# A change to a kernel

A Trainium2 kernel in raw Bass. Each change is traced through the code before it is run; then its result is given, and at the end why.

## The inputs

From the reference program:

~~~python
D_MODEL = 1024
BATCH = 1
SEQ = 512
DEPTH = 2
N_EVEN = (DEPTH + 1) // 2
N_ODD = DEPTH // 2
D_PLE = 256
EPS = 1e-6
CONV_GROUPS = 8
CONV_GROUP_DIM = 64
CONV_DIM = CONV_GROUPS * CONV_GROUP_DIM
CONV_WIDTH = 3
GMLP_HEADS = 8
GMLP_HEAD_DIM = 64
GMLP_DIM = GMLP_HEADS * GMLP_HEAD_DIM
GMLP_CHUNK = 128
EVEN_IN = 3 * CONV_DIM + 2 * GMLP_DIM
EVEN_MIX = CONV_DIM + GMLP_DIM
MLA_HEADS = 8
MLA_NOPE = 64
MLA_ROPE = 32
MLA_V = 64
MLA_QK = MLA_NOPE + MLA_ROPE
Q_LORA = 384
KV_LORA = 256
ROPE_THETA = 10000.0
ATTN_BLOCK = 128
MLSTM_HEADS = 4
MLSTM_QK = 64
MLSTM_V = 128
MLSTM_CHUNK = 64
ODD_IN = Q_LORA + KV_LORA + MLA_ROPE + 2 * MLSTM_HEADS * MLSTM_QK + 2 * MLSTM_HEADS * MLSTM_V + 2 * MLSTM_HEADS
ODD_MIX = MLA_HEADS * MLA_V + MLSTM_HEADS * MLSTM_V
D_FF = -(-8 * D_MODEL // (3 * 256)) * 256
DEPTH_2 = 1
GLA_HEADS = 4
GLA_DK_HEAD = 64
GLA_DV_HEAD = 128
GLA_DK = GLA_HEADS * GLA_DK_HEAD
GLA_DV = GLA_HEADS * GLA_DV_HEAD
GLA_GATE_RANK = 16
GLA_GATE_TAU = 16.0
def setup_inputs(seed=0):
    out = dict(first_inputs(seed))
    for name, value in second_inputs(seed + 1).items():
        if name != "x":
            out[name + "_2"] = value
    return out
def setup_inputs(seed=0):
    import zlib
    import numpy as np
    out = dict(_drawn_inputs(seed))
    spreads = {}
    factors = {'g_ple': 3.712,
     'ev_g_v': 3.423,
     'od_g_qa': 8.0,
     'od_g_kva': 7.628,
     'od_g_q': 8.0,
     'od_g_k': 8.0,
     'od_g_mh': 17.177,
     'gla_b_gate_2': 4.566,
     'gla_norm_2': 29.222,
     'swa_sinks_2': 64.0,
     'ffn_conv_b_2': 24.192,
     'norm_mix_pre_2': 3.241,
     'norm_mix_post_2': 6.798,
     'norm_ffn_pre_2': 4.791,
     'norm_ffn_post_2': 7.002,
     'gla_w_gate_up_2': 2.787,
     'pool_scale_2': 8.0,
     'w_branch_swa_2': 3.461}
    for name, (base, spread) in spreads.items():
        noise = np.random.default_rng([zlib.crc32(name.encode()), seed]).standard_normal(out[name].shape)
        drawn = base * np.exp(spread * noise) if base else spread * noise
        out[name] = __import__('jax').numpy.asarray(drawn.astype(out[name].dtype))
    for name, factor in factors.items():
        out[name] = (out[name] * factor).astype(out[name].dtype)
    return out
~~~

## The kernel

This version passes the check below. Parts that the changes do not touch are left out, as marked.

~~~python
from contextlib import ExitStack
import concourse.bass as bass
from concourse import mybir
F32 = mybir.dt.float32
F32R = mybir.dt.float32r
I32 = mybir.dt.int32
BF16 = mybir.dt.bfloat16
U32 = mybir.dt.uint32
ALU = mybir.AluOpType
ACT = mybir.ActivationFunctionType
AX_X = mybir.AxisListType.X
P = 128
T = 512
NT = T // P
D = 1024
# ... lines 16 to 20 left out
SLOTS = 4
# ... lines 22 to 24 left out
SLOT = 9 * P
DOWN = (8, 7, 7)
BANKS = 4
# ... lines 28 to 65 left out
COLS = {}
# ... lines 67 to 84 left out
    base = {}
    for name, units, outs, works in STAGES:
        base[name] = (u, g, m)
# ... lines 88 to 91 left out
        self.banks, self.full, self.done = banks, full, done
    def bank(self, n):
        return self.banks[n % BANKS]
    def wait_full(self, eng, n, more=0):
        eng.wait_ge(self.full[n % BANKS], more + n // BANKS + 1)
    def wait_done(self, eng, n, more=0):
        eng.wait_ge(self.done[n % BANKS], more + n // BANKS + 1)
# ... lines 99 to 103 left out
        self.eng, self.sem, self.n = eng, sem, 0
    def did(self, ins):
        ins.then_inc(self.sem, 1)
        self.n = self.n + 1
    def settle(self):
        self.eng.wait_ge(self.sem, self.n)
# ... lines 110 to 222 left out
def build(nc, a, out):
    base, n_units = stage_bases()
    with ExitStack() as ctx:
        def sb(name, shape, dt=F32):
            return ctx.enter_context(nc.sbuf_tensor("s_" + name, shape, dt))
        def sem(name):
            return ctx.enter_context(nc.semaphore(name))
# ... lines 230 to 233 left out
        ring = sb("ring", [P, SLOTS, SLOT])
        ring_low = nc.alloc_sbuf_tensor_at("s_ring_low", [P, SLOTS, SLOT], F32R, offset=ring_at)
        ring_high = sb("ring_high", [P, SLOTS, SLOT], F32R)
# ... lines 237 to 243 left out
        tmp = sb("tmp", [P, 4, T])
# ... lines 245 to 251 left out
        ones = sb("ones", [P, P])
# ... lines 253 to 326 left out
        v_m = tmp
# ... lines 328 to 345 left out
        gk, at = region(at, 2, T)
        cum, at = region(at, 2, T)
# ... lines 348 to 350 left out
        near, at = region(at, NT, 512)
# ... lines 352 to 356 left out
        skT, at = region(at, 1, T)
        sv, at = region(at, NT, P)
        svT, at = region(at, T)
# ... lines 360 to 366 stand in the diff
        branch0, at = halves_of("branch0", at, 4)
        sprob, at = region(at, 2, 2, T)
        sprobT, at = region(at, 2, 2, T)
# ... lines 370 to 373 left out
        g_low = tmp[:, 3, :]
        share_rows = tmp[:, 2, :].rearrange("p (a b) -> p a b", a=2)
# ... lines 376 to 410 left out
        def col(name, c=0, n=1):
            return cols[:, COLS[name] + c:COLS[name] + c + n]
# ... lines 413 to 417 left out
        work = Turns([ctx.enter_context(nc.psum_tensor(f"work_bank{i}", [P, 512], F32)) for i in range(BANKS)],
                     sems("work_full", BANKS), sems("work_done", BANKS))
        slot_loaded = sems("slot_loaded", SLOTS)
# ... lines 421 to 461 left out
        angle_ready = sem("angle_ready")
        turned_ready = sem("turned_ready")
# ... lines 464 to 469 stand in the diff
        near_ready = sem("near_ready")
        masks_ready = sem("masks_ready")
# ... lines 472 to 494 left out
        split_ready = sems("split_ready", SLOTS)
        w_high = sem("w_high")
# ... lines 497 to 562 left out
        freed, weights, loads, loaded = [], [], [0] * SLOTS, []
# ... lines 564 to 583 left out
        def unit_size(u):
            array, i = weights[u]
            if array in SIZES:
                return SIZES[array]
            return a[array].shape[2]
# ... lines 589 to 621 left out
        def wait_unit(eng, u, more=0):
            eng.wait_ge(split_ready[u % SLOTS], more + u // SLOTS + 1)
        block = ctx.enter_context(nc.Block())
        @block.sync
        def _(sp):
            for half in range(2):
                cut = slice(512 * half, 512 * half + 512)
                sp.dma_start(ring[:, 0, cut], a["w_even"][16][:, cut]).then_inc(slot_loaded[0] if half else first_loaded, 16)
                sp.dma_start(h[:, half, :], a["x"][:, half, :]).then_inc(x_loaded[half], 16)
            for half in range(2):
                cut = slice(512 * half, 512 * half + 512)
                sp.dma_start(h[:, 2 + half, :], a["x"][:, 2 + half, :]).then_inc(x_loaded[2 + half], 16)
                sp.dma_start(ring[:, 1, cut], a["w_even"][17][:, cut]).then_inc(slot_loaded[1] if half else early_loaded[0], 16)
            sp.dma_start(h[:, 4:6, :], a["x"][:, 4:6, :]).then_inc(x_loaded[4], 16)
            for half in range(2):
                cut = slice(512 * half, 512 * half + 512)
                sp.dma_start(ring[:, 2, cut], a["w_even"][18][:, cut]).then_inc(slot_loaded[2] if half else early_loaded[1], 16)
            sp.dma_start(h[:, 6:8, :], a["x"][:, 6:8, :]).then_inc(x_loaded[5], 16)
            for to, src in pieces(3):
                sp.dma_start(to, src).then_inc(slot_loaded[3], 16)
            for name, units, _, _ in STAGES:
                u0, g, _ = base[name]
                u = max(u0, SLOTS)
# ... lines 645 to 651 left out
                while u < u0 + units:
                    if u - u0 == SLOTS and FFN_UNITS == units:
                        array = weights[u][0]
                        with sp.Fori(1, 2 * FC // SLOTS) as r:
                            for j in range(SLOTS):
                                sp.wait_ge(stream.full[(g + j) % BANKS], r + (g + j) // BANKS)
                                sp.dma_start(ring[:, (u + j) % SLOTS, 0:D].unsqueeze(1),
                                             a[array][bass.ds(SLOTS * r + j, 1)].rearrange("a p n -> p a n")).then_inc(
                                    slot_loaded[(u + j) % SLOTS], 16)
                        u = u0 + 2 * FC
                        continue
                    if u >= SLOTS:
                        sp.wait_ge(*freed[u - SLOTS])
                    for to, src in pieces(u):
                        sp.dma_start(to, src).then_inc(slot_loaded[u % SLOTS], 16)
# ... lines 667 to 670 left out
                                 (h_ended, (DC - LAST_ON_POOL) * i + c - LAST_ON_POOL + 1)))
                    sp.dma_start(out[:, c, half], h[:, c, half]).then_inc(out_stored, 16)
            sp.wait_ge(turned_ready, 1)
# ... lines 674 to 685 stand in the diff
                s = u % SLOTS
                pool.wait_ge(slot_loaded[s], loaded[u])
                w = ring[:, s, 0:32 * DC].rearrange("p (k n) -> p k n", k=DC)
                nc.gpsimd.tensor_tensor(w, w, col("mix_pre", 0, DC).unsqueeze(2).to_broadcast([P, DC, 32]), ALU.mult).then_inc(w_high, 1)
                pool.wait_ge(w_high, u + 1)
                nc.gpsimd.tensor_copy(low_mark[:], ring[:, s, 0:1]).then_inc(split_ready[s], 1)
            def split_in_halves(u):
                s = u % SLOTS
                pool.wait_ge(slot_loaded[s], loaded[u])
                for half in range(2):
                    cut = slice(512 * half, 512 * half + 512)
                    hi = ring_high[:, s, cut]
                    nc.gpsimd.tensor_tensor(hi, ring[:, s, cut], zero[:].to_broadcast([P, 512]), ALU.add).then_inc(*((w_high, 1) if half else (fifth_high, 1)))
                    pool.wait_ge(*((w_high, u + 1) if half else (fifth_high, 1)))
                    nc.gpsimd.tensor_tensor(ring_low[:, s, cut], ring[:, s, cut], hi.bitcast(F32), ALU.subtract).then_inc(
                        *((split_ready[s], 1) if half else (fifth_half, 1)))
# ... lines 702 to 706 left out
                        pool.wait_ge(sums_made, n + c - 1)
                    nc.gpsimd.tensor_tensor(SUMS[stage], last_square(c), SUMS[stage], ALU.add).then_inc(sums_made, 1)
            def split_stage(name, skip=0):
                u0 = base[name][0]
                units = dict((s[0], s[1]) for s in STAGES)[name]
                u = u0 + skip
                while u < u0 + units:
                    first = 1
# ... lines 715 to 727 stand in the diff
                        exponents(u - u0 + 3)
                    if weights[u][0] == "w_low":
                        gain_low(u)
                    else:
                        split(u, unit_size(u))
                    u += 1
            def inter_queries():
                for a in range(2):
                    work.wait_done(pool, TW["inter", a])
                    for e in range(2):
                        work.wait_full(pool, AW["scores", 2 * a + e])
                    nc.gpsimd.tensor_tensor(mq[:, a, P:T], mq[:, a, P:T], inter[:, a, P:T], ALU.mult).then_inc(qi_ready, 1)
            def exponents(n):
                s = 1 << (n - 1)
                c4 = cum.rearrange("p c (n two s) -> p (c n) two s", two=2, s=s)
                e4 = pair[:, n % 2].rearrange("p c (n two s) -> p (c n) two s", two=2, s=s)
                left, right = c4[:, :, 0, :], c4[:, :, 1, :]
                mid = c4[:, :, 0, s - 1:s].to_broadcast([P, T // s, s])
                pool.wait_ge(exponent_ready, 2)
                for q in range(NT):
                    work.wait_full(pool, GW["level", n - 2, q])
                nc.gpsimd.tensor_tensor(e4[:, :, 0, :], mid, left, ALU.subtract)
                nc.gpsimd.tensor_tensor(e4[:, :, 1, :], right, mid, ALU.subtract).then_inc(late_exponent, 1)
# ... lines 751 to 767 left out
            steps.did(nc.gpsimd.memset(ones[:], 1.0))
# ... lines 769 to 771 left out
            pool.wait_ge(slot_loaded[0], 16)
            hi = ring_high[:, 0, 512:D]
            nc.gpsimd.tensor_tensor(hi, ring[:, 0, 512:D], zero[:].to_broadcast([P, 512]), ALU.add).then_inc(w_high, 1)
            pool.wait_ge(w_high, 1)
            nc.gpsimd.tensor_tensor(ring_low[:, 0, 512:D], ring[:, 0, 512:D], hi.bitcast(F32), ALU.subtract).then_inc(split_ready[0], 1)
            for u in (1, 2):
                pool.wait_ge(early_loaded[u - 1], 16)
                hi = ring_high[:, u, 0:512]
                nc.gpsimd.tensor_tensor(hi, ring[:, u, 0:512], zero[:].to_broadcast([P, 512]), ALU.add).then_inc(early_high, 1)
                pool.wait_ge(early_high, u)
                nc.gpsimd.tensor_tensor(ring_low[:, u, 0:512], ring[:, u, 0:512], hi.bitcast(F32), ALU.subtract).then_inc(early_half, 1)
                pool.wait_ge(slot_loaded[u], 16)
                hi = ring_high[:, u, 512:D]
                nc.gpsimd.tensor_tensor(hi, ring[:, u, 512:D], zero[:].to_broadcast([P, 512]), ALU.add).then_inc(w_high, 1)
                pool.wait_ge(w_high, u + 1)
                nc.gpsimd.tensor_tensor(ring_low[:, u, 512:D], ring[:, u, 512:D], hi.bitcast(F32), ALU.subtract).then_inc(split_ready[u], 1)
# ... lines 788 to 811 left out
            for name, units, _, _ in STAGES:
                if name == "odd_out":
                    for u in range(3):
                        split(base[name][0] + u, D)
                    for j in range(2):
                        pool.wait_ge(pair_high_made, j + 1)
                        nc.gpsimd.tensor_tensor(pair_parts[j][:, 0, :], pair_row(j), pair_parts[j][:, 1, :].bitcast(F32),
                                                ALU.subtract).then_inc(pair_low_made, 1)
# ... lines 820 to 837 left out
        def _(pe):
# ... lines 839 to 851 left out
            def row_sum(stage):
                m = base[stage][2]
                pe.wait_ge(sums_made, sums_of(stage) + DC - 1)
                nc.tensor.matmul(work.bank(m)[:], ones[:], SUMS[stage], start=True, stop=True).then_inc(work.full[m % BANKS], 1)
# ... lines 856 to 885 left out
            def features(u, g, n, x=hn_in, order=range(DC)):
                for i in range(n):
                    stream.wait_free(pe, g + i)
                    feature_out(u + i, g + i, x, order)
# ... lines 890 to 924 left out
            def token_part(u, g, i, wait_x=in_order, between=None):
# ... lines 926 to 945 left out
            def token_outs(u, g, wait_x=in_order, after={}, between={}):
                for i in range(4):
                    token_part(u, g, i, wait_x, between.get(i))
# ... lines 949 to 1231 left out
            def chunk_state(c, a):
                m = AW["state", 2 * c + a]
                work.wait_free(pe, m)
                work.wait_done(pe, TW["keys", a])
                if c == 0 and a == 0:
                    for t in range(NT):
                        stream.wait_done(pe, base["odd_tokens"][1] + t)
                    pe.wait_ge(qi_ready, 2)
                for e in range(2):
                    at = c * P + 64 * e
                    mm = nc.tensor.matmul(work.bank(m)[64 * e:64 * e + 64, 0:VX], kw[:, a, at:at + 64], vx[:, c, 2 * a + e, :], start=True,
                                          stop=True)
                mm.then_inc(work.full[m % BANKS], 1)
# ... lines 1245 to 1270 left out
            def mo_half(c, half):
                half_out(base["mla"][0] + c, AG["mo", c], (half,))
# ... lines 1273 to 1286 left out
            def mla():
# ... lines 1288 to 1292 left out
                for n in range(MLA_HEADS):
                    if n == 0:
                        chunk_scores(0)
                        chunk_scores(1)
# ... lines 1297 to 1303 stand in the diff
                        for c in range(2 * n - 4, 2 * n - 2):
# ... lines 1305 to 1310 stand in the diff
                        head_turn(n + 2)
                    head_turned(n)
                pe.wait_ge(hv_ready, NT)
                for h in range(MLSTM_HEADS):
                    turn_chunk("hy", h, hv)
            def odd_out():
# ... lines 1317 to 1328 left out
                features(u + 2, g + 2, 6, odd_y_in, order)
            def low_out(u, g):
                stream.wait_free(pe, g)
                wait_unit(pe, u)
                for k in range(DC):
                    h_ready(pe, "norm_mix2", k)
                    at = 32 * (k % 4)
                    mm = nc.tensor.matmul(stream.bank(g)[at:at + 32, :], ring[:, u % SLOTS, 32 * k:32 * k + 32], h[:, k, :], start=(k < 4),
                                          stop=(k >= 4), tile_position=(0, at))
                mm.then_inc(stream.full[g % BANKS], 1)
            def gla_in():
                u, g, m = base["gla_in"]
                token_outs(u, g, hn_wait("norm_mix2"), {1: lambda: norm_sum("norm_mix2"), 3: lambda: factor_row("norm_mix2")})
                low_out(u + 4, g + 4)
                features(u + 5, g + 5, 1)
# ... lines 1344 to 1350 left out
            def gla():
                u, g, _ = base["gla_in"]
                us, gs, _ = base["swa"]
                for n in range(LEVELS):
                    if n < 4:
                        token_part(u + 9, g + 9, n)
                    else:
                        features(us + n - 4, gs + n - 4, 1)
# ... lines 1359 to 1363 left out
                    for half in range(2):
                        for r in range(2):
                            work.wait_free(pe, GW["level", n, 2 * half + r])
                        for o in range(4):
                            for r in range(2):
                                m = GW["level", n, 2 * half + r]
                                i, c = 2 * half + o // 2, o % 2
                                cut = (slice(64 * r, 64 * r + 64), c, slice(i * P, (i + 1) * P))
                                lhs, rhs = (pair[cut[0], n % 2, c, cut[2]],) * 2 if n else (gk[cut], gq[cut])
# ... lines 1373 to 1375 left out
                features(us + 4, gs + 4, 1)
                pe.wait_ge(far_ready, 1)
                for c in range(2):
                    cuts = [(slice(64 * r, 64 * r + 64), c) for r in range(2)]
# ... lines 1380 to 1389 left out
                    for r in range(2):
                        m = GW["far_b", 2 * c + r]
# ... lines 1392 to 1398 stand in the diff
                pe.wait_ge(near_ready, NT)
                for head in range(GLA_HEADS):
                    work.wait_done(pe, GW["far_b", head])
                    work.wait_done(pe, GW["far_a", head])
                for i in range(NT):
                    m = GW["o", i]
                    work.wait_free(pe, m)
                    for head in range(GLA_HEADS):
                        for j in range(i + 1):
                            w = near[:, i, head * P:(head + 1) * P] if j == i else far[:, head, where[j, i] * P:(where[j, i] + 1) * P]
# ... lines 1409 to 1411 left out
                features(base["pool"][0], base["pool"][1], 1)
                m = GW["sv", 0]
                work.wait_free(pe, m)
                stream.wait_done(pe, gs + 5)
# ... lines 1416 to 1418 left out
            def merge_gate(b, c, halves=(0, 1)):
                half_out(*merge_at(b, "gate", c), halves)
            def half_out(u, g, halves):
                for i in halves:
                    if i == 0:
                        stream.wait_free(pe, g)
                        wait_unit(pe, u)
                    for k in range(4 * i, 4 * i + 4):
                        mm = product(stream.bank(g)[:], weight(u, k * P), lambda p: hn_in(k, p), k == 0, k == DC - 1)
                    if i:
                        mm.then_inc(stream.full[g % BANKS], 1)
# ... lines 1430 to 1461 left out
            def swa():
# ... lines 1463 to 1465 left out
                for n in range(len(SWA_BESIDE) // 2):
# ... lines 1467 to 1487 left out
                    first, second = beside(n)
# ... lines 1489 to 1561 left out
            stream.wait_free(pe, base["convffn"][1])
# ... lines 1563 to 1572 left out
        def _(scalar):
            steps = Steps(scalar, act_steps)
            calls = [0]
            def rsqrt_guess(n, stage=None, t=0, at=0, bank=0):
# ... lines 1577 to 1582 left out
                nc.scalar.activation(rs0[:, t:t + n], ln_ms[:, t:t + n], ACT.Exp, scale=-0.5).then_inc(rs_guessed, 1)
# ... lines 1584 to 1591 left out
            def high(stage, c, may_write=None):
# ... lines 1593 to 1596 left out
                nc.scalar.activation(hn[:, 0, c, :], h[:, c, :], ACT.Copy, scale=col(GAINS[stage], c)).then_inc(hn_high, 1)
                if c >= back:
                    scalar.wait_ge(hn_ready, k + c + 1 - back)
                nc.scalar.activation(gained[:], h[:, c, :], ACT.Copy, scale=col(GAINS[stage], c)).then_inc(hi_made, 1)
# ... lines 1601 to 1613 left out
            def row_scale(stage):
# ... lines 1615 to 1618 left out
                nc.scalar.activation(rstd_row[:], rstd_row[:], ACT.Exp, scale=-0.5).then_inc(row_guessed, 1)
            def post_norm(stage, kept):
                m = base[stage][2]
                work.wait_free(scalar, m)
                for c in range(DC):
# ... lines 1624 to 1626 left out
                    nc.scalar.activation(kept[:, c, :], stream.bank(n)[:], ACT.Copy, scale=col(GAINS[stage], c)).then_inc(
# ... lines 1628 to 1663 left out
            def even_in():
# ... lines 1665 to 1701 left out
                for j in range(4):
# ... lines 1703 to 1705 left out
                    nc.scalar.activation(work.banks[j % 2][:], z_pad[:, j % 2, 2:2 + T], ACT.Copy, scale=col("w_conv", 8 + j)).then_inc(
# ... lines 1707 to 1709 left out
            def ffn(stage):
# ... lines 1711 to 1715 left out
                with scalar.Fori(0, 2 * FC // 4) as i:
                    for b in range(2):
                        n = g + 2 * b
                        scalar.wait_ge(stream.done[n % BANKS], i + n // BANKS + 1)
                        nc.scalar.activation(work.banks[b][:], tmp[:, b, :], ACT.Silu).then_inc(gate_ready, 1)
# ... lines 1721 to 1727 left out
            def ple(stage, next_stage):
# ... lines 1729 to 1739 left out
                for c in range(DC):
# ... lines 1741 to 1744 left out
                    nc.scalar.activation(sigmoids[:], tmp[:, c % 2, :], ACT.Sigmoid).then_inc(gate_ready, 1)
# ... lines 1746 to 1754 left out
            def odd_in():
                g, m = base["odd_in"][1:]
                for c in range(5):
# ... lines 1758 to 1764 left out
                    nc.scalar.activation(lat(c, 0), stream.bank(g + c)[:], ACT.Copy, scale=col("g_qa", c)).then_inc(lat_high, 1)
# ... lines 1766 to 1772 left out
                nc.scalar.activation(work.bank(m + 2)[0:32, :], small[0:32, :], ACT.Identity, bias=b_fi[0:32, :]).then_inc(
# ... lines 1774 to 1781 left out
                nc.scalar.activation(row_r, log_f, ACT.Ln, bias=1.0).then_inc(log_ready, 1)
# ... lines 1783 to 1785 left out
            def odd_tokens():
# ... lines 1787 to 1795 left out
                nc.scalar.activation(exp_m[:], row_cols[:, 16:32], ACT.Exp, scale=-1.0).then_inc(exp_m_ready, 1)
                for h in range(MLSTM_HEADS):
                    m = TW["weights", h]
                    work.wait_full(scalar, m)
                    for c in range(NT):
                        x = nc.scalar.activation(wT[:, h, c * P:(c + 1) * P], work.bank(m)[:, c * P:(c + 1) * P], ACT.Exp,
                                                 bias=row_cols[:, 4 * c + h:4 * c + h + 1])
                    x.then_inc(work.done[m % BANKS], 1)
                for a in range(2):
                    m = TW["inter", a]
                    work.wait_full(scalar, m)
                    for c in range(1, NT):
                        at = 32 + 4 * a + c - 1
                        x = nc.scalar.activation(inter[:, a, c * P:(c + 1) * P], work.bank(m)[:, c * P:(c + 1) * P], ACT.Exp,
                                                 bias=row_cols[:, at:at + 1])
# ... lines 1811 to 1916 left out
            def gla_in():
                g, m = base["gla_in"][1:]
# ... lines 1919 to 1921 left out
                    nc.scalar.activation(gv[:, t, :], stream.bank(g + t)[:], ACT.Copy, scale=rs_col[:, t:t + 1]).then_inc(
                        stream.done[(g + t) % BANKS], 1)
# ... lines 1924 to 1938 stand in the diff
                if n < LEVELS - 2:
                    scalar.wait_ge(*((exponent_ready, n) if n < 3 else (late_exponent, n - 2)))
                    nc.scalar.activation(pair[:, n % 2], pair[:, n % 2], ACT.Exp, scale=1.0 / 16).then_inc(decay_ready, 1)
# ... lines 1942 to 1944 left out
                for sign in range(2):
                    steps.did(nc.scalar.activation(mids[:, 2 * (n % 2) + sign, :, 0:blocks], cum[:, :, s - 1::2 * s], ACT.Copy, scale=(1 - 2 * sign) / 16))
# ... lines 1947 to 1949 left out
                for c in range(2):
                    for b in range(blocks):
                        for half in range(2):
                            at = (2 * b + half) * s
                            x = nc.scalar.activation(pair[:, n % 2, c, at:at + s], cum[:, c, at:at + s], ACT.Exp, scale=(2 * half - 1) / 16,
                                                     bias=mids[:, 2 * (n % 2) + half, c, b:b + 1])
                x.then_inc(decay_ready, 1)
            def take_r():
                for t in range(NT):
                    n = base["gla_in"][1] + 9 + t
# ... lines 1960 to 1962 left out
            def gla():
# ... lines 1964 to 1968 left out
                for c in range(2):
                    for i in range(NT - 1):
                        nc.scalar.activation(kd[:, c, i * P:(i + 1) * P], cum[:, c, i * P:(i + 1) * P], ACT.Exp, scale=-1.0 / 16,
                                             bias=tot16[:, c, i:i + 1])
                    for slot, i in enumerate((1, 3, 2)):
                        nc.scalar.activation(qd[:, c, slot * P:(slot + 1) * P], cum[:, c, i * P:(i + 1) * P], ACT.Exp, scale=1.0 / 16)
                nc.scalar.activation(exp_tot[:], tot16[:], ACT.Exp).then_inc(far_exp, 1)
                scalar.preload_act_table_set("silu_and_others")
                for t in range(NT):
                    stream.wait_done(scalar, base["gla_in"][1] + 9 + t)
# ... lines 1979 to 2029 left out
            def merge_gate(b, c):
                stream.wait_done(scalar, merge_at(b, "gate", c)[1])
                nc.scalar.activation(tmp[:, c % 2, :], tmp[:, c % 2, :], ACT.Tanh, scale=0.5).then_inc(gate_ready, 1)
            def merge():
# ... lines 2034 to 2041 left out
                for i, c in enumerate(POOL_ORDER):
                    n = base["pool_map"][1] + i
                    stream.wait_full(scalar, n)
                    nc.scalar.activation(branch2[:, 0, c, :], stream.bank(n)[:], ACT.Copy, scale=col("pool_scale", c)).then_inc(pool_high, 1)
# ... lines 2046 to 2048 left out
                    else:
                        scalar.wait_ge(merged_made, c + 1)
                        nc.scalar.activation(merged[:, 0, c, :], work.banks[c % 2][:], ACT.Copy, scale=0.5).then_inc(merged_high, 1)
# ... lines 2052 to 2057 stand in the diff
                            c = 2 * i + b + (0 if j == 2 * b else FC)
                            scalar.wait_ge(stream.done[(g + j) % BANKS], i + (g + j) // BANKS + 1)
                            nc.scalar.activation(tmp[:, j, :].unsqueeze(1), work.banks[j][:].unsqueeze(1), ACT.Identity,
                                                 scale=cols[:, bass.ds(c + COLS["cw2"], 1)],
                                                 bias=cols[:, bass.ds(c + COLS["cb"], 1)]).then_inc(conv_started, 1)
                        scalar.wait_ge(conv_ended, 4 * i + 2 * b + 1)
                        nc.scalar.activation(work.banks[2 * b][:], tmp[:, 2 * b, :], ACT.Gelu_apprx_tanh).then_inc(gelu_ready, 1)
# ... lines 2065 to 2092 left out
            gla_in()
# ... lines 2094 to 2102 left out
        def _(dve):
# ... lines 2104 to 2126 left out
            def low(stage, c):
                dve.wait_ge(hi_made, DC * hn_no[stage] + c + 1)
                nc.vector.tensor_tensor(hn[:, 1, c, :], gained_bank(stage, c)[:], hn[:, 0, c, :].bitcast(F32),
                                        ALU.subtract).then_inc(hn_ready, 1)
# ... lines 2131 to 2136 left out
            def norm_scale(stage):
# ... lines 2138 to 2140 left out
                nc.vector.tensor_scalar(ms[:, 0:NT], work.bank(m)[:, 0:NT], 1.0 / D, EPS, ALU.mult, ALU.add).then_inc(ms_ready, 1)
                rsqrt(NT, rs_col, m, m + 1)
            def row_scale(stage):
# ... lines 2144 to 2146 left out
                nc.vector.tensor_scalar(SUMS[stage], work.bank(m)[:], 1.0 / D, EPS, ALU.mult, ALU.add).then_inc(work.done[m % BANKS], 1)
# ... lines 2148 to 2185 left out
            def last_mean(i):
                m, at = base["norm_last"][2] + 2 * i, T // 2 * i
                dve.wait_ge(last_sum, i + 1)
                nc.vector.tensor_scalar(ms[:, HT * i:HT * i + HT], work.bank(m)[:, at:at + HT], 1.0 / D, EPS, ALU.mult, ALU.add).then_inc(ms_ready, 1)
# ... lines 2190 to 2207 left out
            def even_in():
# ... lines 2209 to 2224 left out
                def take_c(j):
# ... lines 2226 to 2228 left out
                    nc.vector.tensor_tensor(tmp[:, j % 2, :], stream.bank(n)[:], r2_row, ALU.mult).then_inc(stream.done[n % BANKS], 1)
                def take_x(j):
# ... lines 2231 to 2233 left out
                    nc.vector.tensor_tensor(z_pad[:, j % 2, 2:2 + T], stream.bank(n)[:], tmp[:, j % 2, :], ALU.mult).then_inc(
# ... lines 2235 to 2251 left out
                for c in range(4):
                    dve.wait_ge(y_high, c + 1)
                    nc.vector.tensor_tensor(y[:, 1, 4 + c, :], work.bank(m + 4 + c)[:], y[:, 0, 4 + c, :].bitcast(F32), ALU.subtract).then_inc(
                        work.done[(m + 4 + c) % BANKS], 1)
                for j in range(4):
# ... lines 2257 to 2270 left out
                    nc.vector.tensor_tensor(y[:, 1, j, :], cv, y[:, 0, j, :].bitcast(F32), ALU.subtract).then_inc(y_ready, 1)
            def ffn(stage):
                g, no = base[stage][1], FFN_NO[stage]
                work.wait_done(dve, base["norm_" + stage][2] + 1)
                with dve.Fori(0, 2 * FC // 4) as i:
                    for b in range(2):
# ... lines 2277 to 2282 left out
                        nc.vector.tensor_tensor(work.banks[2 + b][:], work.banks[b][:], tmp[:, 2 + b, :], ALU.mult).then_inc(product_made, 1)
                        act_low(no, i, b, work.banks[2 + b])
                dve.wait_ge(p_high, no + 1)
                nc.vector.tensor_tensor(p_in[:, 1], p_raw, p_in[:, 0].bitcast(F32), ALU.subtract).then_inc(p_split, 1)
            def act_low(no, i, b, made):
                dve.wait_ge(act_high, FC * no + 2 * i + b + 1)
                hi, lo = (act[:, p, bass.ds(2 * i + b, 1), :] for p in range(2))
                nc.vector.tensor_tensor(lo, made[:].unsqueeze(1), hi.bitcast(F32), ALU.subtract).then_inc(act_ready, 1)
# ... lines 2291 to 2341 left out
            def odd_in():
# ... lines 2343 to 2357 left out
                restart = tmp[0:4, 2, :]
# ... lines 2359 to 2398 left out
                nc.vector.tensor_tensor(p_in[32:64, 0, 0, :], sums[0:32, :], p_in[0:32, 0, 0, :].bitcast(F32), ALU.subtract).then_inc(
# ... lines 2400 to 2451 left out
            def bank_halves(to, m, at):
# ... lines 2453 to 2455 left out
                nc.vector.tensor_tensor(to[at, 1], work.bank(m)[at, :], to[at, 0].bitcast(F32), ALU.subtract).then_inc(
# ... lines 2457 to 2569 left out
            def pair_low(j):
                dve.wait_ge(y_high, 8 + 1 + (1 + MLSTM_HEADS if j == 3 else 0))
                if j < 3:
                    nc.vector.tensor_tensor(y[:, 1, j, :], pair_row(j), y[:, 0, j, :].bitcast(F32), ALU.subtract).then_inc(y_low_made, 1)
                else:
                    m = AW["pair", j]
                    nc.vector.tensor_tensor(y[:, 1, j, :], work.bank(m)[:], y[:, 0, j, :].bitcast(F32), ALU.subtract).then_inc(
                        work.done[m % BANKS], 1)
            def hy_low(h):
                m = AW["hy", h]
                dve.wait_ge(y_high, 8 + 1 + h + 1)
                nc.vector.scalar_tensor_tensor(y[:, 1, 4 + h, :], work.bank(m)[:], half_mh[:, h:h + 1], y[:, 0, 4 + h, :].bitcast(F32),
                                               ALU.mult, ALU.subtract).then_inc(work.done[m % BANKS], 1)
# ... lines 2583 to 2591 left out
            def mla():
# ... lines 2593 to 2627 left out
                for h in range(MLSTM_HEADS):
                    if h + 1 < MLSTM_HEADS:
                        gate_hidden(h + 1)
# ... lines 2631 to 2645 stand in the diff
                cut = lambda x, half: x.rearrange("p c (n two s) -> p (c n) two s", two=2, s=s)[:, :, half, :]
                e = pair[:, n % 2]
                dve.wait_ge(decay_ready, n)
                steps.did(nc.vector.tensor_tensor(cut(e, 0), cut(e, 0), cut(gk, 0), ALU.mult))
                nc.vector.tensor_tensor(cut(e, 1), cut(e, 1), cut(gq, 1), ALU.mult).then_inc(pair_ready, 1)
            def take_rows(to, n, scale=1.0):
                stream.wait_full(dve, n)
                nc.vector.scalar_tensor_tensor(to, stream.bank(n)[0:to.shape[0], :], scale, rstd_row[0:to.shape[0], :], ALU.mult,
                                               ALU.mult).then_inc(stream.done[n % BANKS], 1)
            def take_level(n):
                for q in range(NT):
                    m = GW["level", n, q]
                    work.wait_full(dve, m)
                    acc = near[:, 2 * (q // 2):2 * (q // 2) + 2, :].rearrange("p t (c r b) -> p (t c) r b", c=2, r=2)[:, :, q % 2, :]
# ... lines 2660 to 2663 left out
                        work.wait_done(dve, GW["level", n - 1, q])
                        x = nc.vector.copy_predicated(
                            acc, level_mask[:, n - 1, :].bitcast(U32).unsqueeze(1).to_broadcast([P, 4, P]), o)
# ... lines 2667 to 2694 stand in the diff
                    steps.did(nc.vector.tensor_scalar(tot16[:, c, :], cum[:, c, :].rearrange("p (a b) -> p a b", b=P)[:, :, P - 1],
                                                      1.0 / 16, None, ALU.mult))
                for n in range(3, LEVELS):
# ... lines 2698 to 2702 left out
                for c in range(2):
                    take_rows(sqT[:, c, :], s + c, 64 ** -0.5)
                dve.wait_ge(far_exp, 1)
                for c in range(2):
                    steps.did(nc.vector.tensor_tensor(kd[:, c, 0:3 * P], kd[:, c, 0:3 * P], gk[:, c, 0:3 * P], ALU.mult))
# ... lines 2708 to 2718 left out
                for c in range(2, 4):
                    take_rows(sqT[:, c, :], s + c, 64 ** -0.5)
                for i in range(NT):
                    work.wait_done(dve, GW["level", LEVELS - 1, i])
                for i in range(NT):
                    nc.vector.tensor_copy(stat[:, 60 + i:61 + i], near[:, i, 0:1]).then_inc(near_ready, 1)
                take_rows(skT[:, 0, :], s + 4)
# ... lines 2726 to 2728 left out
                take_rows(svT, s + 5)
# ... lines 2730 to 2749 left out
            def pool_means(n):
# ... lines 2751 to 2765 left out
                nc.vector.tensor_tensor(d[:, 0:w], stat[:, 0:w], v[:, 0:w], ALU.subtract).then_inc(pool_made, 1)
                dve.wait_ge(pool_high, n + 1)
                nc.vector.tensor_tensor(pd[:, 1, c, :], d, pd[:, 0, c, :].bitcast(F32), ALU.subtract).then_inc(pd_ready, 1)
# ... lines 2769 to 2775 left out
            def take_step(n):
# ... lines 2777 to 2785 left out
                nc.vector.tensor_tensor(lo, made, hi.bitcast(F32), ALU.subtract).then_inc(work.done[m % BANKS], 1)
# ... lines 2787 to 2817 left out
            def pool_map():
                for i, c in enumerate(POOL_ORDER):
                    n = base["pool_map"][1] + i
                    dve.wait_ge(pool_high, 4 + i + 1)
                    nc.vector.scalar_tensor_tensor(branch2[:, 1, c, :], stream.bank(n)[:], col("pool_scale", c), branch2[:, 0, c, :].bitcast(F32),
                                                   ALU.mult, ALU.subtract).then_inc(branch_ready, 1)
# ... lines 2824 to 2830 left out
            def merge_branch(b, c):
# ... lines 2832 to 2835 left out
                nc.vector.scalar_tensor_tensor(to, tmp[:, c % 2, :], 1.0, stream.bank(n)[:], ALU.add, ALU.mult).then_inc(
# ... lines 2837 to 2847 left out
                nc.vector.scalar_tensor_tensor(merged[:, 1, c, :], total, 0.5, merged[:, 0, c, :].bitcast(F32), ALU.mult,
                                               ALU.subtract).then_inc(y_ready, 1)
# ... lines 2850 to 2857 left out
            def convffn():
                g, no = base["convffn"][1], FFN_NO["convffn"]
                work.wait_done(dve, base["norm_ffn2"][2] + 1)
                with dve.Fori(0, 2 * FC // 4) as i:
                    for j in range(4):
# ... lines 2863 to 2868 left out
                        nc.vector.scalar_tensor_tensor(tmp[:, j, 1:T], o[:, 0:T - 1], cols[:, bass.ds(c + COLS["cw1"], 1)],
                                                       tmp[:, j, 1:T], ALU.mult, ALU.add).then_inc(dve_steps, 1)
                        dve.wait_ge(dve_steps, steps.n + 4 * i + j + 1)
                        nc.vector.scalar_tensor_tensor(tmp[:, j, 2:T], o[:, 0:T - 2], cols[:, bass.ds(c + COLS["cw0"], 1)],
                                                       tmp[:, j, 2:T], ALU.mult, ALU.add).then_inc(conv_ended, 1)
                        if not gate:
                            dve.wait_ge(conv_ended, 4 * i + j + 1)
                            dve.wait_ge(gelu_ready, 2 * i + b + 1)
                            nc.vector.tensor_tensor(o[:], work.banks[j - 1][:], tmp[:, j, :], ALU.mult).then_inc(product_made, 1)
# ... lines 2878 to 2880 left out
            nc.vector.tensor_copy(ring_high[:, 0, 0:512], ring[:, 0, 0:512]).then_inc(first_high, 1)
            dve.wait_ge(first_high, 1)
            nc.vector.tensor_tensor(ring_low[:, 0, 0:512], ring[:, 0, 0:512], ring_high[:, 0, 0:512].bitcast(F32), ALU.subtract).then_inc(
# ... lines 2884 to 3017 left out
~~~

## The check

Each version is built for the chip and then run in the instruction-level simulator with its race detector on. The run must end, and the outputs must be finite and agree with the reference within bounds. A version can fail by a data race, a semaphore race, a deadlock, NaN or inf, wrong values, a read of memory that it has not written, or a refusal by the build. The simulator fills memory that was never written with NaN and refuses most reads of bytes that still belong to an earlier tile.

## Change 1, to the kernel above

~~~diff
--- before.py
+++ after.py
@@ -360,7 +360,6 @@
         go, _ = region(A + 4 * T, NT, 512)
         psum_a = sqT.rearrange("p a b -> p (a b)")[:, 0:2 * (16 + T)].rearrange("p (a b) -> p a b", a=2)
         go_sq = pair.rearrange("p a b c -> p (a b) c")
-        logit = near[:, 0:2, :]
         log_p = near[:, 2:4, :]
         merged_sum, at = region(A, DC, T)
         branch1, at = halves_of("branch1", at, 4)
@@ -464,6 +463,7 @@
         freq_ready = sem("freq_ready")
         logit_logged = sem("logit_logged")
         exponent_ready = sem("exponent_ready")
+        sixth_high = sem("sixth_high")
         late_exponent = sem("late_exponent")
         decay_ready = sem("decay_ready")
         pair_ready = sem("pair_ready")
@@ -674,12 +674,17 @@
             sp.wait_ge(out_stored, 16 * 2 * DC)
         @block.gpsimd
         def _(pool):
-            def split(u, n, r=0):
+            def low_of_sixth(u):
+                s = u % SLOTS
+                pool.wait_ge(sixth_high, 1)
+                nc.gpsimd.tensor_tensor(ring_low[:, s, 0:D], ring[:, s, 0:D], ring_high[:, s, 0:D].bitcast(F32), ALU.subtract).then_inc(
+                    split_ready[s], 1)
+            def split(u, n, r=0, highs_less=0):
                 s = u % SLOTS
                 pool.wait_ge(slot_loaded[s], 16 * r + loaded[u])
                 hi = ring_high[:, s, 0:n]
                 nc.gpsimd.tensor_tensor(hi, ring[:, s, 0:n], zero[:].to_broadcast([P, n]), ALU.add).then_inc(w_high, 1)
-                pool.wait_ge(w_high, SLOTS * r + u + 1)
+                pool.wait_ge(w_high, SLOTS * r + u + 1 - highs_less)
                 nc.gpsimd.tensor_tensor(ring_low[:, s, 0:n], ring[:, s, 0:n], hi.bitcast(F32), ALU.subtract).then_inc(
                     split_ready[s], 1)
             def gain_low(u):
@@ -715,13 +720,14 @@
                     if u - u0 == SLOTS and name == "convffn":
                         add_squares("norm_ffn2")
                         split_in_halves(u)
-                        for j in range(1, SLOTS):
-                            split(u + j, D)
+                        low_of_sixth(u + 1)
+                        for j in range(2, SLOTS):
+                            split(u + j, D, highs_less=1)
                         first = 2
                     if u - u0 == SLOTS and units == FFN_UNITS:
                         with pool.Fori(first, 2 * FC // SLOTS) as r:
                             for j in range(SLOTS):
-                                split(u0 + j, D, r=r)
+                                split(u0 + j, D, r=r, highs_less=first - 1)
                         u = u0 + 2 * FC
                         continue
                     if name == "swa" and u - u0 + 3 < LEVELS - 2:
@@ -1297,7 +1303,7 @@
                     if n + 1 < MLA_HEADS:
                         head_scores(n + 1)
                     if n == 1:
-                        for c in range(NT - 1):
+                        for c in range(NT - 2):
                             for a in range(2):
                                 chunk_state(c, a)
                     if n in (2, 3):
@@ -1305,6 +1311,9 @@
                             chunk_hidden(c)
                     for c, half in MO_HALVES.get(n, []):
                         mo_half(c, half)
+                    if n == 1:
+                        for a in range(2):
+                            chunk_state(NT - 2, a)
                     if n in PAIR_AT:
                         pair_out(PAIR_AT[n])
                     if n + 2 < MLA_HEADS:
@@ -1392,7 +1401,7 @@
                         work.wait_free(pe, m)
                         nc.tensor.matmul(work.bank(m)[:, 0:2 * P], k(r, 1), q(r, 2, 2), start=True, stop=True).then_inc(
                             work.full[m % BANKS], 1)
-                features(us + 5, gs + 5, 1)
+                    half_out(us + 5, gs + 5, (c,))
                 for n in range(4):
                     stream.wait_done(pe, g + n)
                 where = {(0, 1): 0, (0, 2): 1, (0, 3): 2, (2, 3): 3, (1, 2): 4, (1, 3): 5}
@@ -1924,15 +1933,14 @@
                 take_row("norm_mix2")
                 for c in range(2):
                     work.wait_full(scalar, m + c)
-                    nc.scalar.activation(logit[:, c, :], work.bank(m + c)[:], ACT.Identity, bias=col("gla_b", c)).then_inc(
-                        work.done[(m + c) % BANKS], 1)
+                    steps.did(nc.scalar.activation(work.bank(m + c)[:], work.bank(m + c)[:], ACT.Identity, bias=col("gla_b", c)))
                 for c in range(2):
-                    work.wait_done(scalar, m + c)
-                steps.did(nc.scalar.activation(log_p, logit, ACT.Abs))
-                steps.settle()
-                steps.did(nc.scalar.activation(log_p, log_p, ACT.Exp, scale=-1.0))
-                steps.settle()
-                nc.scalar.activation(log_p, log_p, ACT.Ln, bias=1.0).then_inc(logit_logged, 1)
+                    steps.settle()
+                    steps.did(nc.scalar.activation(log_p[:, c, :], work.bank(m + c)[:], ACT.Abs))
+                    steps.settle()
+                    steps.did(nc.scalar.activation(log_p[:, c, :], log_p[:, c, :], ACT.Exp, scale=-1.0))
+                    steps.settle()
+                    nc.scalar.activation(log_p[:, c, :], log_p[:, c, :], ACT.Ln, bias=1.0).then_inc(logit_logged, 1)
                 decays(1)
                 decays(2)
             def decays(n):
@@ -2052,6 +2060,9 @@
             def convffn():
                 g, no = base["convffn"][1], FFN_NO["convffn"]
                 scalar.preload_act_table_set("gelu_apprx_tanh_and_others")
+                u = base["convffn"][0] + SLOTS + 1
+                scalar.wait_ge(slot_loaded[u % SLOTS], loaded[u])
+                nc.scalar.activation(ring_high[:, u % SLOTS, 0:D], ring[:, u % SLOTS, 0:D], ACT.Copy).then_inc(sixth_high, 1)
                 with scalar.Fori(0, 2 * FC // 4) as i:
                     for b in range(2):
                         for j in (2 * b, 2 * b + 1):
@@ -2631,15 +2642,13 @@
                     hy_low(h)
                 take_pair(3)
                 pair_low(3)
-            def exponents(n, between=None):
+            def exponents(n):
                 s = 1 << (n - 1)
                 c4 = cum.rearrange("p c (n two s) -> p (c n) two s", two=2, s=s)
                 e4 = pair[:, n % 2].rearrange("p c (n two s) -> p (c n) two s", two=2, s=s)
                 left, right = c4[:, :, 0, :], c4[:, :, 1, :]
                 mid = c4[:, :, 0, s - 1:s].to_broadcast([P, T // s, s])
                 steps.did(nc.vector.tensor_tensor(e4[:, :, 0, :], mid, left, ALU.subtract))
-                if between:
-                    between()
                 nc.vector.tensor_tensor(e4[:, :, 1, :], right, mid, ALU.subtract).then_inc(exponent_ready, 1)
             def pairs_of(n):
                 s = 1 << (n - 1)
@@ -2667,28 +2676,34 @@
                     x.then_inc(work.done[m % BANKS], 1)
             def gla():
                 g, s = base["gla_in"][1] + 5, base["swa"][1]
+                restart = tmp[:, 0, :]
+                steps.did(nc.vector.memset(restart, 1.0))
+                steps.settle()
+                steps.did(nc.vector.memset(restart[:, 0:T:P], 0.0))
                 work.wait_done(dve, base["norm_mix2"][2] + 1)
                 take_rows(g_low, g - 1)
                 for c in range(2):
                     take_rows(gq[:, c, :], g + c, 64 ** -0.5)
                 dve.wait_ge(freq_ready, 2)
                 nc.vector.memset(pu[:, :, 0:16], 0.0).then_inc(pad_ready, 1)
-                dve.wait_ge(logit_logged, 1)
                 dve.wait_ge(masks_ready, N_MASKS)
-                steps.did(nc.vector.scalar_tensor_tensor(logit, logit, 0.0, log_p, ALU.min, ALU.subtract))
-                steps.settle()
+                m = base["gla_in"][2]
                 for c in range(2):
-                    for i in range(NT):
-                        tile = slice(i * P, (i + 1) * P)
-                        steps.did(nc.vector.tensor_tensor_scan(cum[:, c, tile], ones[:], logit[:, c, tile], 0.0, ALU.mult, ALU.add))
+                    b = work.bank(m + c)[:]
+                    dve.wait_ge(logit_logged, c + 1)
+                    steps.did(nc.vector.scalar_tensor_tensor(b, b, 0.0, log_p[:, c, :], ALU.min, ALU.subtract))
+                    steps.settle()
+                    nc.vector.tensor_tensor_scan(cum[:, c, :], restart, b, 0.0, ALU.mult, ALU.add).then_inc(work.done[(m + c) % BANKS], 1)
                 take_rows(gk[:, 0, :], g + 2)
-                steps.settle()
+                for c in range(2):
+                    work.wait_done(dve, m + c)
                 dve.wait_ge(tables_loaded, 16 * THIRD_TABLES)
-                exponents(1, lambda: take_rows(gk[:, 1, :], g + 3))
+                exponents(1)
+                exponents(2)
+                take_rows(gk[:, 1, :], g + 3)
                 for c in range(4):
                     stream.wait_done(dve, g + c)
                 pairs_of(1)
-                exponents(2)
                 take_level(0)
                 pairs_of(2)
                 for c in range(2):
~~~

### Trace

1. Hunks in order.
- `logit = near[:, 0:2, :]` goes; `log_p` stays in `near[:, 2:4, :]`.
- New semaphore `sixth_high`.
- Pool: new `low_of_sixth(u)`, which writes `ring_low` and raises `split_ready[s]`; `split` gains `highs_less=0`, subtracted from its `w_high` wait.
- `split_stage`, convffn: unit u0+5 uses `low_of_sixth`, u0+6 and u0+7 use `highs_less=1`, and the `Fori` uses `first - 1`.
- PE: `chunk_state(2, a)` moves behind the `mo_half` calls of n == 1; `features(us + 5, gs + 5, 1)` becomes `half_out(us + 5, gs + 5, (c,))` inside the c loop.
- ACT `gla_in`: the logit stays in banks m and m+1; `logit_logged` now rises twice.
- ACT `convffn`: copies unit u0+5 into `ring_high` and raises `sixth_high`.
- DVE: `exponents` loses `between`; `gla` gains `restart = tmp[:, 0, :]`, scans from PSUM over 512 columns, and calls `exponents(2)` earlier.

2. PSUM logit. ACT writes banks m and m+1 in place; `steps.settle()` then covers both before the first Abs. DVE waits `logit_logged` at c+1 before touching bank m+c. Could ACT and DVE share a bank? After the first Ln, ACT works only on bank m+1 and `log_p[:, 1, :]`, while DVE works on bank m. At 2 the Ln for c=1 is complete, and each preceding step was settled. No collision follows.

3. Release counts. Formerly ACT raised `work.done[(m + c) % BANKS]` once per bank. Now only the DVE scan raises it, once per bank. The count is unchanged and comes after the last reader. `wait_done(dve, m + c)` precedes `exponents(1)`, so `cum` is complete.

4. The scan's values. `restart` is 1 everywhere and 0 at columns 0, 128, 256 and 384. State = restart*state + logit, so it restarts at each 128-column tile, as the four scans did with initial value 0. The first memset is settled before the second; the settle in the c=0 trip covers the second before the scan. One operand in PSUM, the others in SBUF, and an fp32 SBUF output are legal. Other users of `tmp[:, 0, :]` at this point are partly in left-out lines; `g_low` is row 3 and `share_rows` row 2, which do not overlap it.

5. `exponents(2)` writes `pair[:, 0]` and `exponents(1)` writes `pair[:, 1]`, so they are disjoint. `decays(1)` waits `exponent_ready` at 1 and `decays(2)` at 2; the DVE increments come in that order. Pool's `exponents` waits for 2, as before. `gk[:, 1]` is taken before `wait_done(dve, g + c)` for c to 3 and before `pairs_of(1)`, which reads it.

6. PE moves. `half_out` for i=0 does `wait_free`, `wait_unit` and k 0..3 with start at k=0; for i=1 it does k 4..7 and raises `stream.full`. The intervening far matmuls go to work banks, so the open group in the stream bank is untouched. In `mla`, `chunk_state(2, 0)` and `(2, 1)` still follow those of c=0 and 1, and the calls between are `mo_half` on the stream side; at n == 1 no `chunk_hidden` runs. Order among work banks holds.

7. The ACT copy. ACT waits `slot_loaded[u % SLOTS]` for unit u0+5. That DMA was issued after `freed[u - SLOTS]`, which is unit u0+1. `ring_high` in that slot is therefore free of its PE reader. Pool waits `sixth_high` at 1 before subtracting, and PE waits for `split_ready`. The first trips can go on: units u0..u0+3 are split by Pool with no need of `sixth_high`, so PE can reach u0+1 and no cycle with ACT's wait shows.

8. Count `w_high`. At the start: unit 0 raises it once in total and waits for 1; units 1 and 2 wait for `u + 1`. `split` and `gain_low` raise it once per unit and wait for u+1. So after unit u the count is exactly u+1. Write U for convffn's u0. After U+3 the count is U+4. `split_in_halves(U+4)` raises `fifth_high` for the first half and `w_high` for the second: U+5, and its wait is `u + 1` = U+5. Met.

9. Unit U+5: `low_of_sixth` raises only `split_ready`, and ACT raises only `sixth_high`. The count stays at U+5. Unit U+6: count U+6, wait U+6+1-1 = U+6. Met. U+7: count U+7, wait U+7.

10. The `Fori`, r from 2, `highs_less` = 1. D_FF is 2816, so FC = 22 and 2*FC // SLOTS = 11. r=2, j=0: count U+8, wait 8+U+1-1 = U+8. A middle trip, r=6, j=1: unit U+25, count U+25, wait 24+U+1+1-1 = U+25. Last, r=10, j=3: unit U+43, count U+43, wait 40+U+3+1-1 = U+43. All met.

11. After the loop: `u = u0 + 2 * FC` and `continue`. Are there more units? The loop tests `while u < u0 + units`, and the sync queue has the same re-entry with `pieces(u)`. `DOWN = (8, 7, 7)` sums to 22 = FC, which is the down projection cut into ring-sized units (SLOT is 9*P); those weights must follow the 44 gate and up units. The definition of `FFN_UNITS` is left out, but whether they belong to this stage or to a following one, they run through the same `split_stage` body.

12. Unit U+44 takes the tail of the body: not "w_low", so `split(u, unit_size(u))` with `highs_less` at its default 0. Its high add brings `w_high` from U+43 to U+44. Its wait is `SLOTS * 0 + (U+44) + 1 - 0` = U+45. Does some other engine raise `w_high`? Every printed increment is Pool's, one per unit, and the exact counts of step 8 leave no surplus. The next increment would come from unit U+45, which stands behind this wait on Pool's own instruction stream. Nothing can raise it.

13. Consequence: Pool stops, `split_ready` for U+44 never rises, PE stops in `wait_unit`, `out_stored` never reaches its count and sync stays waiting. `units == FFN_UNITS` in the first ffn has `first - 1` = 0 and all its units count, so the hang arises only in convffn.

14. Weighing. The PSUM logit, the restart mask and the split matmul group close on the lines quoted. The missing increment of unit U+5 is compensated in the streamed part and not in the down units after it. The stop is certain on every schedule. The remaining uncertainty is the left-out stage table. The forecast is a hang in the final feed-forward, after the gate and up units.

Verdict before the run: it deadlocks (chance of passing: 5 in 100).

### Result

The version deadlocked.

~~~text
DeadlockException: Deadlock detected!
simulate(): machine quiescent with 21 timeline(s) still parked — deadlock:
  core 0 I-11675: parked on SemWait { wait: SyncWait { sync_type: semaphore, id: 101, ant_name: Some("stream_full1"), wait_mode: sem_ge_imm, wait_value: Some(90), wait_reg: None }, receive_overhead_ns: 8 }
  core 0 I-13851: parked on SemWait { wait: SyncWait { sync_type: semaphore, id: 132, ant_name: Some("sq_ready"), wait_mode: sem_ge_imm, wait_value: Some(73), wait_reg: None }, receive_overhead_ns: 11 }
  core 0 I-1952: parked on SemWait { wait: SyncWait { sync_type: semaphore, id: 204, ant_name: Some("w_high"), wait_mode: sem_ge_imm, wait_value: Some(339), wait_reg: None }, receive_overhead_ns: 35 }
[cut]
~~~

## Trying a fix

Step 12 found this: the parked `w_high` wait for 339 is likely `split` of U+44, whose immediate is U+45, so U would be 294. The list is cut. The tail `split` needs `highs_less=1` for every unit past U+4, in convffn or later.

~~~diff
--- before.py
+++ after.py
@@ -736,5 +736,5 @@
                         gain_low(u)
                     else:
-                        split(u, unit_size(u))
+                        split(u, unit_size(u), highs_less=int(u > base["convffn"][0] + SLOTS))
                     u += 1
             def inter_queries():
~~~

Unit U+44 brings `w_high` to U+44 and now waits for exactly that; each later unit adds one to both sides. Units up to U+4 keep their old wait, and the ACT copy of U+5 stays. The wait remains exact, so the low subtraction still follows its own high add. What remains is a race elsewhere in the change that the hang hid, such as an unprinted user of `tmp[:, 0, :]`, or a unit split in left-out lines. A pass is likelier than not. Chance of passing: 82 in 100.

The patched version passed the check.

The patched version passed, and since the hunks ran together, this supports them without proving any one alone; it was not run on a chip. The patch cures the fault: the wait again asks for exactly the high adds made, the unit's own included, and neither an overlap nor a part of the change is given up. The reading of 339 as U+44, marked likely, rests on left-out lines and stays unconfirmed.

## Why change 1 failed

A wait for at least a count that no remaining increment can reach never ends. The rule follows from the code, and the Trainium skill's "Debugging Trainium Hangs" names an unsatisfiable semaphore wait as a usual cause of a kernel hang, so a chip would hang too (not run). Before the change each unit raised `w_high` once, so `u + 1` was exact for the tail as well.

The trace in hindsight. The forecast of a hang was right, with the right cause; steps 8 to 10 and step 12 decided it, and their counts hold.

One detail of step 7 does not hold as written: the load of unit U+5 does not pass through `sp.wait_ge(*freed[u - SLOTS])`. Sync loads it in its `Fori`, at r = 1 and j = 1, after `sp.wait_ge(stream.full[(g + j) % BANKS], r + (g + j) // BANKS)`. That count is reached when the product of unit U+1 is full, so the conclusion that the slot is free of its PE reader stands.

Step 11 inferred the down units from `DOWN`, because `FFN_UNITS` and `weights` are left out. The patched version lowers the wait of every unit that the tail splits past U+4, in convffn or a later stage. Its pass confirms that such a wait was one too high, but not which stage holds the unit. Step 4 rested partly on left-out users of `tmp`, and step 7 on the left-out filling of `loaded`. The patched version keeps those lines and passes, which settles them for the simulator only.

To carry over. When one unit's increment of a cumulatively counted semaphore moves to another semaphore, recount every later wait on the old one, including units after a streamed loop, and check that any correction reaches the units behind the loop's `continue`.
